# A change to a kernel

A Trainium2 kernel in raw Bass. Each change is traced through the code before it is run; then its result is given, and at the end why.

## The inputs

From the reference program:

~~~python
D_MODEL = 1024
BATCH = 1
SEQ = 512
DEPTH = 1
DEC_BATCH = 8
DEC_SEQ = 1
PAST_LEN = 4096
PAGE_SIZE = 128
SB_HEADS = 8
SB_HEAD_DIM = 64
SB_WIDTH = SB_HEADS * SB_HEAD_DIM
SB_BLOCK = 128
SB_BIAS_HI = -2.0
SB_BIAS_LO = -10.0
GLA_HEADS = 4
GLA_DK = 64
GLA_DV = 128
GLA_KW = GLA_HEADS * GLA_DK
GLA_VW = GLA_HEADS * GLA_DV
GLA_GATE_RANK = 16
GLA_GATE_TAU = 16.0
GLA_CHUNK = 64
PEER_HEADS = 8
PEER_N_KEYS = 128
PEER_N_EXPERTS = PEER_N_KEYS * PEER_N_KEYS
PEER_TOPK = 16
PEER_QDIM = 256
PEER_HALF = PEER_QDIM // 2
PEER_BLOCK = 256
PLE_DIM = 256
RMS_EPS = 1e-6
_IN_SIZES = (SB_WIDTH, SB_WIDTH, SB_WIDTH,
             GLA_KW, GLA_KW, GLA_VW, GLA_VW,
             GLA_GATE_RANK,
             D_MODEL, D_MODEL)
IN_COLS = sum(_IN_SIZES)
_IN_SPLITS = tuple(int(s) for s in np.cumsum(_IN_SIZES)[:-1])
kernel_name = 'hybrid_stickbreak_gla_peer_step'
~~~

The reference program's inputs, by name, type and shape:

~~~text
x_prompt: float32 [1, 512, 1024]
x_sample: float32 [8, 1, 1024]
p_prompt: float32 [1, 1, 512, 256]
p_sample: float32 [1, 8, 1, 256]
cache_k: float32 [1, 320, 128, 8, 64]
cache_v: float32 [1, 320, 128, 8, 64]
state_gla: float32 [1, 8, 4, 64, 128]
page_table: int32 [8, 32]
norm1_g: float32 [1, 1024]
w_in: float32 [1, 1024, 5136]
b_gate: float32 [1, 2, 1024]
qa_norm_g: float32 [1, 64]
ka_norm_g: float32 [1, 64]
sb_bias: float32 [1, 8]
w_alpha: float32 [1, 16, 256]
b_alpha: float32 [1, 256]
ob_norm_g: float32 [1, 128]
w_up_a: float32 [1, 512, 1024]
w_up_b: float32 [1, 512, 1024]
w_o: float32 [1, 1024, 1024]
norm2_g: float32 [1, 1024]
w_peer_q: float32 [1, 1024, 2048]
peer_sub_keys: float32 [1, 8, 2, 128, 128]
expert_u: float32 [1, 16384, 1024]
expert_v: float32 [1, 16384, 1024]
norm3_g: float32 [1, 1024]
w_ple: float32 [1, 256, 1024]
w_ple_gate: float32 [1, 1024, 1024]
~~~

## The kernel

This version passes the check below. Parts that the changes do not touch are left out, as marked.

~~~python
from contextlib import ExitStack
import numpy as np
import concourse.bass as bass
from concourse import mybir
F32 = mybir.dt.float32
U32 = mybir.dt.uint32
I32 = mybir.dt.int32
ALU = mybir.AluOpType
ACT = mybir.ActivationFunctionType
AX = mybir.AxisListType
P = 128
D = 1024
KD = D // P
SEQ = 512
NB = 8
# ... lines 16 to 22 left out
H = 8
HD = 64
# ... lines 25 to 30 left out
PAGES = 32
PAGE_ROW = H * HD
PAGE_COLS = 32
# ... lines 34 to 42 left out
QUAD = 4
K_QUADS = 3
RING_K = QUAD * K_QUADS
RING_V = 8
HALF_V = RING_V // 2
V_ROUNDS = PAGES // RING_V
V_EARLY = 5
V_FIRST = V_EARLY * PAGES
V_BANK = (7, 0, 0, 0, 2, 0, 2, 0)
V_NEXT = (False, True, True, True, True, True, False, False)
V_AFTER = {2: 2, 3: 3, 5: 4, 6: 5, 7: 6}
KEYS_BANK = (6, 1, 1, 1)
Z_BANKS = ((2, 3, 4), (5, 6, 7))
Y_BANK = 1
Z_PARTS = (((0, 0),), ((1, 0), (3, 384)), ((2, 0),))
Z_AT = {0: 0, 1: 512, 3: 896, 2: 1024}
Z_COLS = 1280
BEHIND_AT = {0: 512, 1: 768}
FOLD_AT = {1: 1, 4: 2}
PAGES_BESIDE = {0: 2, 1: 2, 3: 0, 2: 0}
# ... lines 63 to 70 stand in the diff
           5: ((6, 0), (6, 1)), 6: ((6, 2), (6, 3)), 7: ((6, 4), (6, 5))}
V_IN_PQ = {0: (6, 6), 1: (7, 0), 2: (7, 2), 3: (7, 4), 4: (7, 6)}
FOLD_WO = {2: 4, 6: 5}
FOLD_PQ = {3: 6, 5: 7}
FIRST_QUERIES, FIRST_LISTS = 10, 7
QUERIES_AT = ({-1: 9, 0: 10, 1: 11, 3: 12, 4: 13, 5: 14, 6: 15},
              {g: j for j, g in enumerate((49, 50, 51, 52, 55, 56, 57, 58, 61, 62, 63, 64, 67, 68, 69, 70))})
LISTS_AT = ({0: 7, 3: 8, 4: 9, 5: 10, 6: 11, 9: 12, 10: 13, 11: 14, 12: 15},
            {g + 3: j for g, j in QUERIES_AT[1].items()})
PAIRS_AT = {(0, 1): 1, (0, 2): 7, (0, 3): 13, (1, 0): 17, (1, 1): 23, (1, 2): 29, (1, 3): 35,
            (2, 0): 56, (2, 1): 62, (2, 2): 68, (2, 3): 74, (3, 0): 78, (3, 1): 82, (3, 2): 86, (3, 3): 90}
PASS_AT = 11
EMBED_AT = (76, 89, 102)
SAMPLE_ROUND = 16
SAMPLES_AT = 92
QUARTERS_STEP, EMBEDDINGS_STEP = 24, 24
# ... lines 87 to 95 left out
S_QA, S_KA, S_QB, S_KB, S_VA, S_VB, S_RB, S_GA, S_GB = 0, 4, 8, 10, 12, 16, 20, 24, 32
S_UP, S_WO, S_PQ, S_END = 40, 48, 56, 72
FRONT = (*range(S_QA, S_KA), *range(S_QB, S_VA), *range(S_VB, S_RB), *range(S_VA, S_VB), *range(S_KA, S_QB), *range(S_RB, S_GA))
# ... lines 99 to 119 left out
def _consts():
    i, j = np.arange(P)[:, None], np.arange(P)[None, :]
    pieces = [
        ("ident", i == j),
# ... lines 124 to 128 left out
        ("page_reset", np.broadcast_to(np.arange(512) % PAGES != 0, (P, 512))),
# ... lines 130 to 132 left out
        ("own_head", i[:, 0:1] % PAGE_COLS == np.arange(H)[None, :]),
# ... lines 134 to 141 left out
    at = 0
# ... lines 143 to 150 left out
        self.eng, self.own, self.count, self.last = eng, own, {}, None
    def also(self, op, *args, signal=None, **kw):
        sem = signal if signal is not None else self.own
        key = sem.name
        self.count[key] = self.count.get(key, 0) + 1
        op(*args, **kw).then_inc(sem, 1)
        self.last = (sem, self.count[key])
# ... lines 158 to 169 left out
def build(nc, A):
    with ExitStack() as ctx:
        COLS = 53200
        arena = ctx.enter_context(nc.sbuf_tensor("arena", [P, COLS], F32))
        bank = [ctx.enter_context(nc.psum_tensor(f"bank{i}", [P, 512], F32))[:, :] for i in range(8)]
# ... lines 175 to 178 left out
        kept, at = lay(0, [("consts", N_CONST), ("vecs", 32), ("wring", RING_W * 1024)])
# ... lines 180 to 196 left out
        front4, end4 = lay(zone4, [
            ("xT", 8 * T), ("zs", 2048), ("part", 1024), ("kring", RING_K * PAGE_ROW),
            ("vring", RING_V * PAGE_ROW), ("la", 2 * T), ("abT", T), ("pt", NB * PAGES), ("abw", KD * HP // 2), ("alw", 256),
# ... lines 200 to 202 left out
        assert back4["diag"][1] <= zone4 + NB * PAGE_ROW
# ... lines 204 to 209 left out
        def view(name):
            a, b = maps[name]
            return arena[:, a:b]
# ... lines 213 to 216 left out
        ident = cst("ident")
# ... lines 218 to 242 left out
        xT = view("xT").rearrange("p (m t) -> p m t", m=8)
        qbc = view("xT")[:, 0:NB * PAGE_ROW].rearrange("p (b c) -> p b c", b=NB)
# ... lines 245 to 255 left out
        q_rows, q_gain, q_dump = (view("part")[:, P * n:P * n + P] for n in range(3))
        q_root = view("part")[:, 3 * P:3 * P + 2]
        last_q_weights = view("zs")[:, 1024:2048]
        head_part = lambda u: slice(HD * u, HD * u + HD)
# ... lines 260 to 295 left out
        one_group = view("top")[:, QUARTER + P:QUARTER + P + PAGE_COLS]
# ... lines 297 to 306 left out
        both_halves = ((slice(0, HP), slice(HP, P)), (slice(HP, P), slice(0, HP)))
# ... lines 308 to 319 left out
            return xn2A[:, t] if t < 2 else xn2B[:, t - 2]
        h1_quarters = h1B[:, 2, 0:QUARTER]
        group = lambda q: slice(PAGE_COLS * q, PAGE_COLS * q + NB)
        chunk = lambda q: slice(QUARTER * q, QUARTER * q + QUARTER)
        def end_buffers(t):
            return (fin, xn3T, (2, 3), (0, 1)) if t == NT - 1 else (fin, xn3T, (4, 5), (6, 7))
        def gate_made(t, c2):
            return 4 * t + c2 + (4 if t == NT - 1 else 1)
        def embedding_made(t, c2):
            return 4 * t + c2 + (1 if t == NT - 1 else 3)
        def embedding_banks(t):
            return (4, 5) if t == NT - 1 else end_buffers(t)[2]
        def wo_bank(p, half, n):
            return 4 + 2 * half + n if p == 0 else ((4, 5, 6), (7, 4, 5))[half][n]
        scratch_s = nc.dram_tensor("scratch_scores", (NB, 16 * NKEYS), F32, kind="Internal").ap()
        scratch_v = nc.dram_tensor("scratch_best", (NB, 16 * TOPK), F32, kind="Internal").ap()
# ... lines 336 to 342 stand in the diff
        def tile_items(s, kind, j):
            for half in range(2):
                items.append((kind, j, half))
            ends[s] = len(items)
        for j in range(4):
            tile_items(S_QA + j, "qk", j)
        for j in range(2):
            tile_items(S_QB + j, "qkb", j)
        AB_ITEM = len(items)
        items += [("ab", 0, 0), ("ab", 0, 1)]
        for j in range(2, 4):
            tile_items(S_QB + j, "qkb", j)
        ALPHA_ITEM = len(items)
        items += [("alpha", m, half) for m in range(2) for half in range(2)]
        VB_ITEM = len(items)
        for s, kind in ((S_VB, "vb"), (S_VA, "va")):
            items += [(kind, t, 0) for t in range(5)]
# ... lines 360 to 375 left out
        sq_ready, mean1, std1, xn_ready = sem("sq_ready"), sem("mean1"), sem("std1"), sem("xn_ready")
        proj_ready, proj_taken, kstep = sem("proj_ready"), sem("proj_taken"), sem("kstep")
        qksq, qkmean, qkstd, qk_done = sem("qksq"), sem("qkmean"), sem("qkstd"), sem("qk_done")
        qb_ready, qb_taken, qb_landed, front_set = (sem(n) for n in ("qb_ready", "qb_taken", "qb_landed", "front_set"))
# ... lines 380 to 450 left out
        def _(sp):
            def stream(a, b):
                for n in range(a, b):
                    if n >= RING_W:
                        sp.wait_ge(*slot_free(n - RING_W))
                    sp.dma_start(wring[:, n % RING_W], A["w_stream"][stream_tile(n)]).then_inc(w_in_slot[n % RING_W], 16)
            for k in range(4):
                sp.dma_start(xT[:, 2 * k:2 * k + 2], A["xT"][:, 2 * k:2 * k + 2]).then_inc(x_landed[k], 16)
                if k == 0:
                    sp.dma_start(vecs[:, 0:N_VEC], A["vecs"]).then_inc(vecs_landed, 16)
            stream(0, 2)
            sp.dma_start(view("consts"), A["consts"][:, 0:N_CONST]).then_inc(consts_landed, 16)
            stream(2, 3)
            sp.dma_start(last_q_weights, A["w_stream"][S_QA + 3]).then_inc(qb_landed, 16)
            sp.wait_ge(front_set, 4)
            sp.dma_start(abw[:, :, 0:RANK], A["w_ab"]).then_inc(wab_landed, 16)
# ... lines 467 to 477 stand in the diff
            sp.wait_ge(table_landed, 16)
            read_numbers = {}
            def early_pages(first, end):
                for n in range(first, end):
                    if n % RING_V == 0:
                        read_numbers[n // RING_V] = page_numbers(mybir.EngineType.SP, n, RING_V)
                    page, s = read_numbers[n // RING_V][n % RING_V], n % RING_V
                    sp.wait_ge(v_free, n + 1)
                    sp.dma_start(vring[:, s, :], A["cache_v"][bass.ds(page, 1)].rearrange("a p n -> (a p) n")).then_inc(v_early[s], 16)
            early_pages(0, RING_V)
            stream(16, 21)
            sp.wait_ge(proj_taken, LATE_ITEM)
            sp.wait_ge(vs_taken, 2)
            sp.dma_start(A["new_v"][0:SEQ].rearrange("(t p) c -> p t c", p=P), vab[:, 0:NT, 0:512]).then_inc(out_done, 16)
            sp.dma_start(A["new_v"][SEQ:T], vab[0:NB, NT, 0:512]).then_inc(out_done, 16)
            sp.wait_ge(sc_ready, 4)
# ... lines 494 to 514 left out
            early_pages(6 * RING_V, 4 * PAGES + RING_V)
            for m in range(8):
                stream(gate_use(0, m, 0) + RING_W, gate_use(0, m, 0) + 2 * RING_W)
                if m == 0:
                    sp.wait_ge(y_ready, 4)
                    sp.wait_ge(out_done, 16 * 5)
                    sp.dma_start(g2, A["norm2_g"].partition_broadcast(P)).then_inc(second_landed, 16)
                    sp.dma_start(sk, A["sub_keysT"]).then_inc(second_landed, 16)
                elif 4 <= m < 7:
                    early_pages(4 * PAGES + (m - 3) * RING_V, 4 * PAGES + (m - 2) * RING_V)
# ... lines 525 to 528 left out
            def other_lists(t, pair):
# ... lines 530 to 532 left out
                slots = slice(PAIR_SLOTS * pair + (HEAD_SLOTS if t == pair == 0 else 0), PAIR_SLOTS * pair + PAIR_SLOTS)
# ... lines 534 to 536 left out
            def other_first_lists():
                slots = slice(0, HEAD_SLOTS)
# ... lines 539 to 542 left out
            sp.wait_ge(k_sum, K_QUADS + NB * PAGES // QUAD)
# ... lines 544 to 597 left out
            sp.dma_start(g3, A["norm3_g"].partition_broadcast(P)).then_inc(late_landed, 16)
# ... lines 599 to 621 left out
            for b in range(NB):
                w = P // NB
                sp.dma_start(sx[b * w:(b + 1) * w], scratch_x[b].partition_broadcast(w)).then_inc(sample_in, 16)
            put_rows(1)
            put_rows(2)
            for c2 in range(2):
                cols = slice(512 * c2, 512 * c2 + 512)
# ... lines 629 to 635 left out
        def _(pool):
# ... lines 637 to 646 left out
            for n in range(NB * PAGES // QUAD):
                if n % 2 == 0:
                    pages = page_numbers(mybir.EngineType.Pool, n * QUAD, 2 * QUAD)
                i = n % K_QUADS
                pool.wait_ge(k_sum, n + 1)
                for u in range(QUAD):
                    load_page(kring[:, QUAD * i + u], A["cache_k"], k_landed[i], pages[QUAD * (n % 2) + QUAD - 1 - u])
            following = page_numbers(mybir.EngineType.Pool, V_FIRST, RING_V)
            for i in range(V_FIRST // RING_V, NB * PAGES // RING_V):
                pages = following
                if i + 1 < NB * PAGES // RING_V:
                    following = page_numbers(mybir.EngineType.Pool, (i + 1) * RING_V, RING_V)
                for s in range(RING_V):
                    n = i * RING_V + s
                    slot, landed, _ = value_slot(n)
                    if n < V_FIRST + RING_K:
                        pool.wait_ge(k_sum, K_QUADS + NB * PAGES // QUAD)
# ... lines 664 to 670 left out
            for t in range(NT):
                for i in range(rounds_of(t)):
                    for s in ((0, 2, 4, 6, 1, 3, 5, 7) if t == i == 0 else range(RING_G)):
# ... lines 674 to 692 left out
                        if samples:
                            rows = sidx[:, s:s + 1]
                        else:
                            rows = (expert_sw[:, t % 2] if s % 2 else expert[:, t])[:, first_slot(t, i) + s:first_slot(t, i) + s + 1]
                        pool.indirect_dma_start(gring[:, s, :], None, A["experts"],
                                                bass.IndirectOffsetOnAxis(ap=rows, axis=0)).then_inc(g_landed[s], 16)
        @block.scalar
        def _(act):
            c = Steps(act, act_steps)
            A_ = nc.scalar.activation
            for k in range(0, KD, 2):
                act.wait_ge(x_landed[k // 2], 16)
                c.also(A_, qk[:, k], xT[:, k], ACT.Square, signal=sq_ready)
# ... lines 706 to 715 left out
            def take(i):
                kind, j, half = items[i]
# ... lines 718 to 720 left out
                if kind == "qk":
                    c.also(A_, qk[:, j, a:b], src, ACT.Copy, signal=proj_taken)
                elif kind == "ab":
                    c.also(A_, abT[:, a:b], src, ACT.Copy, signal=proj_taken)
                elif kind == "qkb":
                    c.also(A_, qkb[:, j, a:b], src, ACT.Copy, scale=(GDK ** -0.5 if j < 2 else 1.0), signal=proj_taken)
                elif kind == "alpha":
                    c.also(A_, la[:, j, a:b], src, ACT.Identity, bias=vecs[:, V_BA + j:V_BA + j + 1], signal=proj_taken)
                elif kind in ("va", "vb"):
                    o = 0 if kind == "va" else 512
                    out = vab[:, j, o:o + 512] if j < NT else vs_sums[kind == "va"]
                    c.also(A_, out, item_bank(i), ACT.Copy, signal=proj_taken)
# ... lines 733 to 735 left out
            def take_sample_rows(n):
                act.wait_ge(vs_ready, n + 1)
                o = (512, 0)[n]
                c.also(A_, vab[0:NB, NT, o:o + 512], bank[6 + n][0:NB, :], ACT.Copy, signal=vs_taken)
# ... lines 740 to 751 left out
                    c.also(A_, norm_buffers(j)[0][:, a:b], qk[:, j, a:b], ACT.Square, signal=qksq)
            def roots(j):
                for half, (a, b) in enumerate(HALVES):
                    act.wait_ge(qkmean, 2 * j + half + 1)
                    inverse_root(norm_buffers(j)[1][:, a:b], bank[6 + half][:, 0:HALF], qkstd)
            def key_root(j, half):
                a, b = HALVES[half]
                act.wait_ge(qkmean, 2 * j + half + 1)
                inverse_root(norm_buffers(j)[1][:, a:b], bank[6][:, 0:HALF], qkstd)
            def take_tile(i):
                take(i)
                take(i + 1)
            def sample_query_roots():
                act.wait_ge(qb_ready, 2)
                c.also(A_, q_gain, bank[5][:, P:2 * P], ACT.Copy)
                for u in range(2):
# ... lines 768 to 786 stand in the diff
            act.wait_ge(la_in, 1)
            c.then(A_, la_tmp, la_tmp, ACT.Exp, scale=-1.0)
            c.then(A_, la_tmp, la_tmp, ACT.Ln, bias=1.0, signal=gla_e)
            for t in range(2):
                take(VB_ITEM + t)
            flat = lambda x: x.rearrange("p m t -> p (m t)")
            act.wait_ge(la_in, 2)
            c.also(A_, flat(qt), flat(kt), ACT.Exp, scale=1.0 / TAU, signal=gla_e)
            c.then(A_, flat(kt), flat(kt), ACT.Exp, scale=-1.0 / TAU, signal=gla_e)
            c.also(A_, flat(kd), flat(kd), ACT.Exp, scale=1.0 / TAU, signal=gla_e)
            c.also(A_, flat(qe), flat(cum), ACT.Exp, scale=1.0 / TAU, signal=gla_e)
            c.also(A_, sample_decay, la[:, :, SEQ:T], ACT.Exp, scale=1.0 / TAU, signal=gla_e)
            for i in range(VB_ITEM + 2, VB_ITEM + 5):
                take(i)
            take_sample_rows(0)
            for i in range(VB_ITEM + 5, LATE_ITEM):
                take(i)
# ... lines 804 to 812 left out
            def take_v(b):
                act.wait_ge(v_done, b + 1)
                if V_NEXT[b]:
                    c.also(A_, v_cols[:, :, b], bank[V_BANK[b]][:, 0:4], ACT.Copy)
                    c.then(A_, bank[V_BANK[b]][:, :], cst("zero").to_broadcast([P, 512]), ACT.Copy, signal=v_taken)
                else:
                    c.also(A_, v_cols[:, :, b], bank[V_BANK[b]][:, 0:4], ACT.Copy, signal=v_taken)
            def take_rows(u):
                for par in range(2):
# ... lines 822 to 824 left out
                    c.also(A_, dst, src, ACT.Copy, signal=o_taken)
            late = lambda n: take(LATE_ITEM + n)
            for m in range(2):
                act.wait_ge(kd_tr, m + 1)
                c.also(A_, kdr[:, :, m, :], bank[m].rearrange("p (t c) -> p t c", t=NT), ACT.Copy, signal=kd_rows)
# ... lines 830 to 858 left out
            for par in range(2):
# ... lines 860 to 862 left out
                c.also(A_, dst, src, ACT.Copy, signal=o_taken)
# ... lines 864 to 911 left out
            for h in range(H):
# ... lines 913 to 919 left out
                if h % 2 == 1:
                    act.wait_ge(y_ready, h // 2 + 1)
                    c.also(A_, yaT[:, h // 2, 0:SEQ], bank[Y_BANK][:, :], ACT.Copy, signal=y_taken)
# ... lines 923 to 947 left out
            def x2_columns(t):
# ... lines 949 to 951 left out
                if t < NT:
                    for k2 in range(2):
                        act.wait_ge(x2t_ready, 2 * t + k2 + 1)
                        c.also(A_, xn2T[p][:, 4 * k2:4 * k2 + 4, col:col + P],
                               bank[4 + 2 * (t % 2) + k2].rearrange("p (k c) -> p k c", k=4), ACT.Copy, signal=x2t_taken)
                else:
                    act.wait_ge(x2t_ready, 2 * NT + 1)
                    c.also(A_, xn2T[p][:, :, col:col + NB], bank[4][:, 0:64].rearrange("p (k c) -> p k c", k=8), ACT.Copy, signal=x2t_taken)
            def take_queries(p, j):
# ... lines 961 to 966 left out
                c.also(A_, qp[:, j % 2, 0:b - a], bank[4 + j % 2][:, 0:b - a], ACT.Copy, signal=pq_taken)
            def take_scores(p, j):
# ... lines 969 to 975 left out
                last = A_(s_ring[:, j % RING_S, 0:2 * P], bank[6 + j % 2][:, 0:2 * P], ACT.Copy)
                if p == 1:
                    last = A_(s_ring[0:NB, j % RING_S, 2 * P:3 * P], bank[6 + j % 2][0:NB, 2 * P:3 * P], ACT.Copy)
# ... lines 979 to 1000 left out
            def softmax_exp(t, pair=0):
                act.wait_ge(soft_in, 4 * t + pair + 1)
                heads = slice(2 * pair + (t == pair == 0), 2 * pair + 2) if t < NT else slice(0, PH)
                c.also(A_, top[0:ROWS[t], 1, heads], top[0:ROWS[t], 1, heads], ACT.Exp, signal=soft_e)
            for j in range(FIRST_QUERIES):
                if j in FOLD_PQ:
                    take_v(FOLD_PQ[j])
                if j == 5:
                    c.settle()
                    c.also(A_, yaT[:, :, SEQ:T], v_cols, ACT.Copy, signal=y_taken)
# ... lines 1011 to 1024 left out
            def x3_half(t, c2):
# ... lines 1026 to 1028 left out
                c.also(A_, columns[:, 4 * c2:4 * c2 + 4, 0:R],
                       bank[banks[c2]][:, 0:4 * R].rearrange("p (k c) -> p k c", k=4), ACT.Copy, signal=x3t_taken)
# ... lines 1031 to 1033 left out
            def ple_sigmoid_half(t, c2):
                R = ROWS[t]
                rows, _, _, banks = end_buffers(t)
# ... lines 1037 to 1039 left out
                c.also(A_, rows[0:R, 512 * c2:512 * c2 + 512], bank[banks[c2]][0:R, :], ACT.Sigmoid, scale=rstd2[0:R, 5 + t:6 + t], signal=ple_sig)
# ... lines 1041 to 1078 left out
            def slot_weights(t, i, g):
                n = t * 64 + i * 4 + g + 1
                two = slice(2 * g, 2 * g + 2)
# ... lines 1082 to 1085 left out
                for s in (2 * g, 2 * g + 1):
                    slot = first_slot(t, i) + s
                    weight = sgate[:, s:s + 1] if samples else (gate_sw[:, t % 2] if s % 2 else gate[:, t])[:, slot:slot + 1]
                    last = A_(coef[:, s:s + 1], weight, ACT.Copy, scale=act_g[:, s:s + 1])
# ... lines 1090 to 1092 left out
                for s in (2 * g, 2 * g + 1):
                    rows, mask = (diag[:, s, 0:NB], cst("sample_of")) if samples else (diag[:, s], cst("ident64"))
                    last = A_(rows, mask, ACT.Copy, scale=coef[:, s:s + 1])
# ... lines 1096 to 1126 left out
            c.also(A_, x3_quarters, bank[6][:, QUARTER:2 * QUARTER], ACT.Copy, signal=x3t_taken)
# ... lines 1128 to 1134 left out
        def _(dve):
# ... lines 1136 to 1139 left out
            for k in range(1, KD, 2):
                dve.wait_ge(x_landed[k // 2], 16)
                c.also(V.tensor_tensor, qk[:, k], xT[:, k], xT[:, k], ALU.mult, signal=sq_dve)
# ... lines 1143 to 1145 left out
            for k in range(KD):
                c.also(V.scalar_tensor_tensor, out=xn[:, k], in0=xT[:, k], scalar=vecs[:, V_G1 + k:V_G1 + k + 1], in1=rstd,
                       op0=ALU.mult, op1=ALU.mult, signal=xn_ready)
            dve.wait_ge(front_set, 5)
            c.then(V.tensor_copy, xs_pad[:, :, 0:NB], xn[:, :, SEQ:T], signal=xn_ready)
            dve.wait_ge(consts_landed, 16)
            c.also(V.tensor_scalar, vecs[:, V_QG:V_QG + 1], vecs[:, V_QG:V_QG + 1], HD ** -0.5, None, ALU.mult, signal=qb_ready)
            dve.sem_inc(k_sum, K_QUADS)
            dve.wait_ge(qb_taken, 1)
            for u in range(2):
                c.also(V.scalar_tensor_tensor, out=q_rows[:, head_part(u)], in0=bank[5][:, head_part(u)], scalar=q_root[:, u:u + 1],
                       in1=q_gain[:, head_part(u)], op0=ALU.mult, op1=ALU.mult, signal=xn_ready if u else None)
            def head_norm(j):
                gain = V_QG if j < 4 else V_KG
                dve.wait_ge(qkstd, 2 * (j + 1))
                std = qa_std[:, j] if j < 4 else ob_tmp[:, (j - 4) % 3]
                c.then(V.scalar_tensor_tensor, out=qk[:, j], in0=qk[:, j], scalar=vecs[:, gain:gain + 1], in1=std,
                       op0=ALU.mult, op1=ALU.mult, signal=qk_done)
            z4 = zs.rearrange("p (b h g) -> p b g h", b=NB, h=H)
# ... lines 1165 to 1170 stand in the diff
            def sum_heads(n):
                i, b, first = n % K_QUADS, n // (PAGES // QUAD), PAGES - QUAD - QUAD * (n % (PAGES // QUAD))
                dve.wait_ge(k_mul, n + 1)
                V.tensor_reduce(z4[:, b:b + 1, first:first + QUAD, :].rearrange("p a c h -> p (a c) h"),
                                kring[:, QUAD * i:QUAD * i + QUAD].rearrange("p u (h d) -> p u h d", d=HD), AX.X, ALU.add).then_inc(k_sum, 1)
            def keys(steps):
                for step in range(key_steps[0], key_steps[0] + steps):
                    if step % 2 == 0:
                        multiply_keys(step // 2)
                    else:
                        sum_heads(step // 2)
                key_steps[0] += steps
            def two_samples(q):
                return zs[:, 512 * q:512 * q + 512]
            def scores_bias(q):
                dve.wait_ge(k_sum, K_QUADS + 2 * PAGES // QUAD * (q + 1))
# ... lines 1187 to 1189 left out
                brow = bias_row.rearrange("p (b h g) -> p b h g", b=1, g=1).to_broadcast([P, 2, H, PAGES])
                c.also(V.tensor_tensor, zb3, zb3, brow, ALU.add)
                c.then(absolute, part_l, two_samples(q), signal=zb_ready)
            def scores_softplus(q):
                dve.wait_ge(dec_l, q + 1)
                c.also(V.scalar_tensor_tensor, out=part_l, in0=two_samples(q), scalar=0.0, in1=part_l, op0=ALU.max, op1=ALU.add)
                c.then(V.tensor_tensor_scan, part_sum, cst("page_reset"), part_l, 0.0, ALU.mult, ALU.add, signal=dec_sp)
            def scores_argument(q):
                dve.wait_ge(dec_z, q + 1)
                c.also(V.tensor_tensor, two_samples(q), two_samples(q), bank[KEYS_BANK[q]][:, :], ALU.add, signal=dec_arg)
            def own_heads(b):
                if b < V_EARLY:
                    dve.wait_ge(v_free, RING_V + (b + 1) * PAGES)
                else:
                    dve.wait_ge(v_wide_free, (b - V_EARLY + 1) * PAGES)
                if b >= 2:
                    dve.wait_ge(v_done, b - 1)
# ... lines 1207 to 1217 stand in the diff
            dve.wait_ge(wab_landed, 96)
            laf = view("la")
            dve.wait_ge(proj_taken, VB_ITEM)
            c.then(absolute, la_tmp, laf, signal=la_in)
            keys(2)
            dve.wait_ge(gla_e, 1)
            dve.wait_ge(reset_landed, 16)
            c.also(V.scalar_tensor_tensor, out=laf, in0=laf, scalar=0.0, in1=la_tmp, op0=ALU.min, op1=ALU.subtract)
            c.settle()
            for m in range(2):
                c.also(V.tensor_tensor_scan, cum[:, m], chunk_reset, la[:, m, 0:SEQ], 0.0, ALU.mult, ALU.add)
            c.settle()
            chunks = lambda x: x.rearrange("p m (c i) -> p (m c) i", i=CHUNK)
            ch = chunks(cum)
            c.also(V.tensor_tensor, chunks(kt), ch, ch[:, :, CHUNK // 2 - 1:CHUNK // 2].to_broadcast([P, 2 * NCH, CHUNK]), ALU.subtract)
            c.also(V.tensor_tensor, chunks(kd), ch[:, :, CHUNK - 1:CHUNK].to_broadcast([P, 2 * NCH, CHUNK]), ch, ALU.subtract, signal=la_in)
            keys(4)
# ... lines 1235 to 1241 left out
            keys(12)
            mask4 = cst("gla_mask").rearrange("p (a c) -> p a c", a=1).to_broadcast([P, 4, P])
# ... lines 1244 to 1258 left out
            def sample_state(b):
                dve.wait_ge(vb_ready, b + 1)
                for par in range(2):
                    rows = slice(64 * par, 64 * par + 64)
                    for m in range(2):
                        v_b = bank[b % 2][rows, (2 * m + par) * GDV:(2 * m + par + 1) * GDV]
                        last = V.scalar_tensor_tensor(out=sstate[rows, b, m], in0=v_b, scalar=qkb[rows, 2 + m, SEQ + b:SEQ + b + 1],
                                                      in1=sstate[rows, b, m], op0=ALU.mult, op1=ALU.add)
                last.then_inc(vb_taken, 1)
            gla_masks(0)
            keys(1)
            gla_states(0)
            keys(4)
            scores_bias(0)
            keys(1)
            scores_softplus(0)
            keys(1)
            gla_masks(1)
            scores_argument(0)
            keys(1)
            head_norm(4)
            gla_states(1)
            head_norm(5)
            keys(5)
            head_norm(6)
            dve.wait_ge(state_landed, 16)
            dec = sample_decay.rearrange("p m (b o) -> p b m o", o=1).to_broadcast([P, NB, 2, GDV])
            c.then(V.tensor_tensor, sstate, sstate, dec, ALU.mult)
            head_norm(7)
            sample_state(0)
            for b in range(1, NB):
                keys(1)
                sample_state(b)
# ... lines 1292 to 1298 stand in the diff
                c.also(V.scalar_tensor_tensor, out=srb[:, h, a:b], in0=ob[:, h, a:b], scalar=vecs[:, V_OG:V_OG + 1], in1=srb[:, h, a:b],
                       op0=ALU.mult, op1=ALU.mult)
                c.also(V.scalar_tensor_tensor, out=srb[:, h, a2:b2], in0=ob[:, h, a2:b2], scalar=vecs[:, V_OG:V_OG + 1],
                       in1=ob_tmp[:, h % 3, a2:b2], op0=ALU.mult, op1=ALU.mult)
                c.then(V.tensor_tensor, srb[:, h, a:b], srb[:, h, a:b], ob_tmp[:, h % 3, a:b], ALU.mult, signal=yb_ready)
            for h in range(GH):
                ob_norm(h)
                keys(2)
            keys(3)
            scores_bias(1)
            for h in range(H):
                at = 2 * Z_COLS * (h % 2)
                logits, soft = tmp[:, at:at + Z_COLS], tmp[:, at + Z_COLS:at + 2 * Z_COLS]
                keys(1)
                dve.wait_ge(att_l, 7 * (h + 1))
                c.also(V.tensor_tensor, soft, logits, soft, ALU.add, signal=att_sp)
                behind_1, behind_0 = logits[:, BEHIND_AT[1]:BEHIND_AT[1] + P], logits[:, BEHIND_AT[0]:BEHIND_AT[0] + 2 * P]
# ... lines 1316 to 1318 left out
                if h == 0:
                    scores_softplus(1)
                    keys(1)
# ... lines 1322 to 1324 left out
                keys(HEAD_KEYS[h] - (2 if h == 0 else 1))
# ... lines 1326 to 1350 left out
            def two_best(values, best, where, done=None):
                for part in range(2):
                    pick = slice(8 * part, 8 * part + 8)
# ... lines 1354 to 1368 left out
            FIRST_HALF, LAST_HALF, ALL = slice(0, PH // 2), slice(PH // 2, PH), slice(0, PH)
            def select_lists(t, heads):
                R = ROWS[t]
                s4 = v16[t][0:R].rearrange("p (h c) k -> p h c k", c=2)[:, heads]
                slots = slice(heads.start % 4, heads.start % 4 + heads.stop - heads.start)
                c4 = cand[0:R, slots].rearrange("p h (i j) -> p h i j", i=TOPK)
                wide = [R, heads.stop - heads.start, TOPK, TOPK]
                s1 = s4[:, :, 0].rearrange("p h (k o) -> p h k o", o=1).to_broadcast(wide)
                s2 = s4[:, :, 1].rearrange("p h (o k) -> p h o k", o=1).to_broadcast(wide)
# ... lines 1378 to 1382 left out
            def select_places(t, heads, done):
                R = ROWS[t]
                c.settle()
                best = top[0:R, 0, heads, 0:1].to_broadcast([R, heads.stop - heads.start, TOPK])
# ... lines 1387 to 1389 left out
                lists = slice(2 * heads.start, 2 * heads.stop)
# ... lines 1391 to 1394 left out
            def select_keys(t, part, heads):
# ... lines 1396 to 1398 left out
                iota = cst("iota16")[0:R].rearrange("p (a b j) -> p a b j", a=1, b=1).to_broadcast(wide)
                c.settle()
                place = top[0:R, 5 + part, heads].rearrange("p h (k o) -> p h k o", o=1).to_broadcast(wide)
                keys_of = i16f[0:R].rearrange("p (h c) (o k) -> p h c o k", c=2, o=1)[:, heads, part].to_broadcast(wide)
# ... lines 1403 to 1405 left out
            def select_end(t, heads, exped, done):
                R, each = ROWS[t], heads.stop - heads.start
                slots = slice(TOPK * heads.start, TOPK * heads.stop)
# ... lines 1409 to 1415 left out
                c.then(V.tensor_tensor, gate[0:R, t, slots].rearrange("p (h k) -> p h k", h=each), top[0:R, 1, heads],
                       den[0:R, heads].rearrange("p (h o) -> p h o", o=1).to_broadcast([R, each, TOPK]), ALU.mult, signal=done)
            def select_pair(t, pair, end):
                heads = slice(2 * pair, 2 * pair + 2)
# ... lines 1420 to 1427 left out
            def select_first(h):
                heads = slice(h, h + 1)
# ... lines 1430 to 1435 left out
            def select_samples(n):
                if n in (0, 2):
                    select_lists(NT, FIRST_HALF if n == 0 else LAST_HALF)
                if n < 4:
                    select_best(NT, slice(2 * n, 2 * n + 2))
# ... lines 1441 to 1447 left out
            for m in range(8):
                keys(GATE_KEYS[m])
# ... lines 1450 to 1490 left out
            def embed(t):
                R = ROWS[t]
                rows, _, banks, _ = end_buffers(t)
                dve.wait_ge(ple_sig, 2 * (t + 1))
                for c2 in range(2):
                    dve.wait_ge(ple_ready, embedding_made(t, c2))
                    ff = rows[0:R, 512 * c2:512 * c2 + 512]
                    c.also(V.tensor_tensor, ff, ff, bank[banks[c2]][0:R, :], ALU.mult)
                c.then(V.tensor_tensor, h1row(t)[0:R], h1row(t)[0:R], rows[0:R], ALU.add, signal=y_out)
# ... lines 1500 to 1543 left out
            def quarter_tables():
                c.also(V.tensor_tensor, one_group, cst("ident64")[:, 0:PAGE_COLS], cst("ident64")[:, PAGE_COLS:HP], ALU.add)
                for q in range(4):
                    rows = slice(PAGE_COLS * q, PAGE_COLS * q + PAGE_COLS)
                    c.also(V.tensor_copy, g3_quarters[rows], g3[rows, chunk(q)])
                c.then(V.tensor_copy, same_token.rearrange("p (q t) -> p q t", q=4),
                       one_group.rearrange("p (q t) -> p q t", q=1).to_broadcast([P, 4, PAGE_COLS]), signal=quarters_set)
# ... lines 1551 to 1566 left out
            last_cols = (slice(0, 512), slice(512, D))
# ... lines 1568 to 1601 left out
        def _(pe):
            mm, tr = nc.tensor.matmul, nc.tensor.transpose
            wide = lambda name: cst(name).to_broadcast([P, P])
            pe.wait_ge(front_set, 2)
            for k in range(KD):
                pe.wait_ge(sq_dve if k % 2 else sq_ready, k // 2 + 1)
                for half, (a, b) in enumerate(HALVES):
                    last = mm(bank[6 + half][:, 0:HALF], mean_column.to_broadcast([P, P]), qk[:, k, a:b], start=(k == 0), stop=(k == KD - 1))
# ... lines 1610 to 1624 left out
            def project_half(s, half, cols=None):
                w = weights(FRONT.index(s)).rearrange("p (k c) -> p k c", k=KD)
                a, b = cols or HALVES[half]
                out = item(made_items[0])[:, 0:b - a]
                made_items[0] += 1
                for k in range(KD):
                    if s == S_QA and half == 0:
                        pe.wait_ge(xn_ready, k + 1)
                    last = mm(out, w[:, k], xn[:, k, a:b], start=(k == 0), stop=(k == KD - 1))
                last.then_inc(proj_ready, 1)
            def project(s):
                for half in range(2):
                    project_half(s, half)
            def head_means(j):
                pe.wait_ge(qksq, 2 * (j + 1))
                if j >= 1:
                    pe.wait_ge(qkstd, 2 * j)
                if j == 4:
                    pe.wait_ge(qb_taken, 1)
                sq = qa_sq[:, j % 2] if j < 4 else ob_tmp[:, (j - 4) % 3]
                for half, (a, b) in enumerate(HALVES):
                    mm(bank[6 + half][:, 0:HALF], cst("mean_head"), sq[:, a:b], start=True, stop=True).then_inc(qkmean, 1)
            def key_mean(j, half):
                a, b = HALVES[half]
                pe.wait_ge(qksq, 2 * (j + 1))
                pe.wait_ge(qkstd, 2 * j + half)
                mm(bank[6][:, 0:HALF], cst("mean_head"), ob_tmp[:, (j - 4) % 3, a:b], start=True, stop=True).then_inc(qkmean, 1)
            def sample_queries():
                pe.wait_ge(qb_ready, 1)
                mm(bank[5][:, P:2 * P], vecs[:, V_QG:V_QG + 1].to_broadcast([P, P]), ident, start=True, stop=True)
                pe.wait_ge(xn_ready, KD + 1)
                pe.wait_ge(qb_landed, 16)
                tiles = [(weights(j) if j < 3 else last_q_weights).rearrange("p (k c) -> p k c", k=KD) for j in range(4)]
                for k in range(KD):
                    for j in range(4):
# ... lines 1660 to 1678 stand in the diff
                made_items[0] += 1
                for k in range(KD):
                    rows = slice(32 * (k % 4), 32 * (k % 4) + 32)
                    last = mm(out[rows], abw[:, k], xn[:, k, a:b], start=(k < 4), stop=(k >= 4), skip_group_check=True)
                last.then_inc(proj_ready, 1)
            for j in range(2, 4):
                project(S_QB + j)
            pe.wait_ge(proj_taken, AB_ITEM + 2)
            for m in range(2):
                for a, b in HALVES:
                    mm(item(made_items[0])[:, 0:HALF], alw[:, m * P:m * P + P], abT[:, a:b], start=True, stop=True).then_inc(proj_ready, 1)
                    made_items[0] += 1
            def fold_samples(n):
                i = VB_ITEM + 5 * n + 4
                pe.wait_ge(proj_taken, i + 1)
                if n == 0:
                    pe.wait_ge(qb_taken, 1)
                    pe.wait_ge(qkstd, 8)
                mm(bank[6 + n][0:NB, :], cst("own_head"), vs_sums[n], start=True, stop=True).then_inc(vs_ready, 1)
            pe.wait_ge(xn_ready, KD + 1)
            for s0 in (S_VB, S_VA):
                for q in range(4):
# ... lines 1701 to 1708 left out
                    if q % 2 == 1:
                        out = item(made_items[0] + NT) if q == 1 else bank[(made_items[0] + NT) % 6]
                        for k in range(2 * q - 2, 2 * q + 2):
                            rows = slice(32 * (k % 4), 32 * (k % 4) + 32)
                            wk = weights(FRONT.index(s0 + k // 2)).rearrange("p (k c) -> p k c", k=2)[:, k % 2]
                            last = mm(out[rows], xs_pad[:, k], wk, start=(k < 4), stop=(k >= 4), skip_group_check=True)
# ... lines 1715 to 1721 left out
            def later_keys(q):
                pe.wait_ge(dec_sp, q + 1)
                late = lambda x: x.rearrange("p (r g) -> p r g", g=PAGES)
                out = bank[KEYS_BANK[q]][:, :]
                mm(out, cst("neg_tri"), part_l, start=True, stop=True)
                mm(late(out)[:, :, 1:PAGES], wide("neg_one"), late(part_sum)[:, :, 0:PAGES - 1],
                   start=False, stop=True, skip_group_check=True).then_inc(dec_z, 1)
            w4 = zs.rearrange("p (b h g) -> p b g h", b=NB, h=H)
            zrow = cst("zero").to_broadcast([P, 512])
            def v_page(b, n, group):
                slot, landed, count = value_slot(b * PAGES + n)
                pe.wait_ge(landed, count)
                at = PAGE_COLS * group
                mm(bank[V_BANK[b]][at:at + H, :], w4[:, b, PAGES - 1 - n], slot, start=False, stop=True,
# ... lines 1736 to 1755 left out
            for m in range(2):
                for t in range(NT):
                    last = tr(bank[m][:, t * P:t * P + P], kd[:, m, t * P:t * P + P], ident)
# ... lines 1759 to 1761 left out
            qrow = lambda par: slice(64 * par, 64 * par + 64)
            def gla_scores(u):
                if u == 1:
                    pe.wait_ge(o_taken, 2)
                for tt in range(2):
                    for m in range(2):
                        t = slice((2 * u + tt) * P, (2 * u + tt) * P + P)
# ... lines 1769 to 1773 left out
            def gla_updates(u):
# ... lines 1775 to 1777 left out
                for tt in range(2):
                    for m in range(2):
                        for c2 in range(2):
                            for par in range(2):
                                t = 2 * u + tt
                                h = 2 * m + par
                                rows = qrow(c2)
                                last = mm(bank[c2][qrow(par), (2 * tt + m) * P:(2 * tt + m) * P + P],
                                          kdr[rows, t, m, 64 * par:64 * par + 64], vab[rows, t, 512 + h * P:512 + h * P + P],
# ... lines 1787 to 1805 left out
            def late(n):
                if n < 8:
                    project_half(S_KA + n // 2, n % 2)
                else:
                    project_half(S_RB + n - 8, 0, PASS_COLS[0])
            def sample_values(b):
# ... lines 1812 to 1816 left out
                mm(bank[b % 2][:, :], ident[0:NB, b:b + 1].to_broadcast([NB, P]), vab[0:NB, NT, 512:1024], start=True, stop=True).then_inc(vb_ready, 1)
# ... lines 1818 to 1829 left out
            pe.wait_ge(qkstd, 10)
# ... lines 1831 to 1875 left out
            def head_scores(h):
                m, rows = h // 2, qrow(h % 2)
                for j, parts in enumerate(Z_PARTS):
                    for n, col in parts:
                        mm(bank[Z_BANKS[h % 2][j]][:, col:col + SEQ - P * n], qk[rows, 4 + m, n * P:n * P + P], qk[rows, m, n * P:SEQ],
                           start=(col == 0), stop=True, skip_group_check=True)
                    blocks = bank[Z_BANKS[h % 2][j]].rearrange("p (a c) -> p a c", c=P)[:, 0:3 * len(parts) - 2:3]
                    mask = cst("neg_mask").rearrange("p (a c) -> p a c", a=1).to_broadcast([P, len(parts), P])
                    mm(blocks, ident, mask, start=False, stop=True, skip_group_check=True).then_inc(z_ready, 1)
# ... lines 1885 to 1997 left out
            def x2_transposes(t):
# ... lines 1999 to 2003 left out
                for k in range(KD):
# ... lines 2005 to 2008 left out
                    last = tr(out[:, col:col + R], xn2row(t)[0:R, k * P:k * P + P], ident[0:R, 0:R])
# ... lines 2010 to 2064 left out
            def x3_transposes(t):
# ... lines 2066 to 2070 left out
                for k in range(KD):
                    if k == 4 and t == NT - 1:
                        pe.wait_ge(xn3_ready, 2 * t + 2)
                    last = tr(bank[banks[k // 4]][:, (k % 4) * R:(k % 4) * R + R], xn2row(t)[0:R, k * P:k * P + P], ident[0:R, 0:R])
# ... lines 2075 to 2094 left out
            def expert_values(g, start=False):
                for c2 in range(2):
                    cols = slice(D + 512 * c2, D + 512 * c2 + 512)
                    for s in (2 * g, 2 * g + 1):
                        for r in range(2):
                            rows, out = both_halves[r] if s % 2 else (both_halves[r][0], both_halves[r][0])
                            last = mm(bank[2 * r + c2][out, :], diag[rows, s], gring[rows, s, cols],
# ... lines 2102 to 2116 left out
            def sample_gate():
                pe.wait_ge(xn3_ready, 2 * NT + 2)
                for n in range(2):
                    last = tr(bank[6][:, QUARTER + n * P:QUARTER + n * P + P], xn3_quarters[:, n * P:n * P + P], ident)
# ... lines 2121 to 2124 left out
                for n in range(2):
                    for r in range(4):
                        columns = x3_quarters[:, n * P + PAGE_COLS * r:n * P + PAGE_COLS * r + NB]
# ... lines 2128 to 2185 left out
def kernel(x_prompt, x_sample, p_prompt, p_sample, cache_k, cache_v, state_gla, page_table, norm1_g, w_in, b_gate,
# ... lines 2187 to 2212 left out
    feeds = {
        "consts": _consts(),
        "vecs": vecs,
        "xT": by_feature(x),
# ... lines 2217 to 2221 left out
        "cache_k": n(cache_k)[0].reshape(-1, P, PAGE_ROW),
        "cache_v": n(cache_v)[0].reshape(-1, P, PAGE_ROW),
# ... lines 2224 to 2236 left out
    for name, a in feeds.items():
        arrays[name + "_in"] = np.ascontiguousarray(a)
        aps[name] = nc.dram_tensor(name + "_in", a.shape, mybir.dt.from_np(a.dtype), kind="ExternalInput").ap()
    for name, shape in outs.items():
        aps[name] = nc.dram_tensor(name + "_out", shape, F32, kind="ExternalOutput").ap()
# ... lines 2242 to 2246 left out
    sp = r["gla_prompt_out"].reshape(2, GDK, 2, GDV).transpose(2, 0, 1, 3).reshape(1, 1, GH, GDK, GDV)
# ... lines 2248 to 2250 left out
~~~

## The check

Each version is built for the chip and then run in the instruction-level simulator with its race detector on. The run must end, and the outputs must be finite and agree with the reference within bounds. A version can fail by a data race, a semaphore race, a deadlock, NaN or inf, wrong values, a read of memory that it has not written, or a refusal by the build. The simulator fills memory that was never written with NaN and refuses most reads of bytes that still belong to an earlier tile.

## Change 1, to the kernel above

~~~diff
--- before.py
+++ after.py
@@ -63,8 +63,9 @@
 HALF_HD = 32
 V_IN_HEADS = (((1, 7),), ((2, 0), (2, 1), (2, 2)), ((2, 3), (2, 4)), ((2, 5), (2, 6), (2, 7)), ((3, 0), (3, 1)),
               ((3, 2), (3, 3)), ((3, 4), (3, 5)), ((3, 6), (3, 7)))
-HEAD_KEYS = (4, 4, 4, 3, 3, 3, 3, 2)
-EARLY_KEYS = (2, 3, 3, 13)
+HEAD_KEYS = (4, 3, 3, 3, 3, 3, 3, 2)
+FIRST_KEYS = 6
+EARLY_KEYS = (3, 3, 3, 11)
 GATE_KEYS = (4, 4, 4, 4, 4, 4, 2, 0)
 V_IN_GATES = {4: ((4, 0), (4, 1)), 5: ((4, 2), (4, 3)), 6: ((4, 4), (4, 5)), 7: ((4, 6), (4, 7))}
 V_IN_WO = {0: ((5, 0),), 1: ((5, 1), (5, 2)), 2: ((5, 3), (5, 4)), 3: ((5, 5), (5, 6)), 4: ((5, 7),),
@@ -336,7 +337,6 @@
         scratch_i = nc.dram_tensor("scratch_places", (NB, 16 * TOPK), U32, kind="Internal").ap()
         scratch_e = nc.dram_tensor("scratch_expert", (NB, SEL), U32, kind="Internal").ap()
         scratch_g = nc.dram_tensor("scratch_gate", (NB, SEL), F32, kind="Internal").ap()
-        scratch_q = nc.dram_tensor("scratch_q", (NB, PAGE_ROW), F32, kind="Internal").ap()
         scratch_x = nc.dram_tensor("scratch_x", (NB, D), F32, kind="Internal").ap()
         items = []
         ends = {}
@@ -467,11 +467,7 @@
             for g in range(4):
                 sp.dma_start(alw[32 * g:32 * g + RANK], A["w_alpha"]).then_inc(wab_landed, 16)
             sp.dma_start(bias_row, A["sb_bias"].partition_broadcast(P)).then_inc(wab_landed, 16)
-            sp.wait_ge(xn_ready, KD + 2)
-            for j in range(4):
-                sp.dma_start(scratch_q[:, P * j:P * j + P], q_rows[PAGE_COLS * j:PAGE_COLS * j + NB]).then_inc(qb_landed, 16)
-            sp.wait_ge(qb_landed, 16 + 64)
-            sp.dma_start(view("xT")[:, 0:NB * PAGE_ROW], scratch_q.rearrange("b c -> (b c)").partition_broadcast(P)).then_inc(qb_landed, 16)
+            sp.wait_ge(qb_ready, 2)
             stream(3, 8)
             sp.dma_start(chunk_reset, A["consts"][:, N_CONST:N_CONST + SEQ]).then_inc(reset_landed, 16)
             stream(8, 16)
@@ -768,19 +764,30 @@
                     c.also(A_, q_dump[:, head_part(u)], bank[5][:, head_part(u)], ACT.Square, accum_out=q_root[:, u:u + 1])
                 c.then(A_, q_root, q_root, ACT.Ln, bias=eps_column, scale=1.0 / HD)
                 c.then(A_, q_root, q_root, ACT.Exp, scale=-0.5, signal=qb_taken)
+            def spread_queries(b):
+                act.wait_ge(qb_ready, 3 + b)
+                c.also(A_, qbc[:, b], bank[6 + b % 2][:, :], ACT.Copy, signal=qb_taken)
             act.wait_ge(xn_ready, KD)
             for j in range(4):
                 take(2 * j)
                 if j == 0:
                     sample_query_roots()
+                elif j == 3:
+                    roots(0)
                 take(2 * j + 1)
                 squares(j)
-                if j >= 1:
-                    roots(j - 1)
+                if j < 3:
+                    spread_queries(2 * j)
+                    spread_queries(2 * j + 1)
+                if j == 3:
+                    roots(1)
             take_tile(8)
-            roots(3)
+            roots(2)
             take(10)
             take(11)
+            roots(3)
+            for b in range(6, NB):
+                spread_queries(b)
             take_tile(AB_ITEM)
             for i in range(AB_ITEM + 2, VB_ITEM):
                 take(i)
@@ -1165,6 +1172,8 @@
             key_steps = [0]
             def multiply_keys(n):
                 i, b = n % K_QUADS, n // (PAGES // QUAD)
+                if n % (PAGES // QUAD) == 0:
+                    dve.wait_ge(qb_taken, b + 2)
                 dve.wait_ge(k_landed[i], 16 * QUAD * (n // K_QUADS + 1))
                 four = kring[:, QUAD * i:QUAD * i + QUAD]
                 V.tensor_tensor(four, four, qbc[:, b:b + 1, :].to_broadcast([P, QUAD, PAGE_ROW]), ALU.mult).then_inc(k_mul, 1)
@@ -1207,11 +1216,10 @@
                 own = cst("own_head").rearrange("p (h o) -> p h o", o=1).to_broadcast([P, H, HD])
                 by_head = lambda x: x.rearrange("p (h d) -> p h d", d=HD)
                 c.also(V.tensor_tensor, by_head(v_own[b % 2]), by_head(bank[V_BANK[b]][:, :]), own, ALU.mult, signal=v_masked)
+            keys(FIRST_KEYS)
             for j in range(4):
                 head_norm(j)
-                if j == 0:
-                    dve.wait_ge(qb_landed, 16 + 64 + 16)
-                elif j == 3:
+                if j == 3:
                     c.settle()
                     dve.sem_inc(v_free, RING_V)
                 keys(EARLY_KEYS[j])
@@ -1292,7 +1300,7 @@
             dve.wait_ge(vb_taken, NB)
             dve.sem_inc(ss_ready, 1)
             own_heads(0)
-            keys(6)
+            keys(3)
             def ob_norm(h):
                 dve.wait_ge(ob_std, 2 * (h + 1))
                 (a, b), (a2, b2) = PASS_COLS
@@ -1660,19 +1668,36 @@
                         last = mm(bank[5][PAGE_COLS * j:PAGE_COLS * j + PAGE_COLS, 0:P], xs_pad[:, k], tiles[j][:, k],
                                   start=(k == 0), stop=(k == KD - 1), skip_group_check=True)
                 last.then_inc(qb_ready, 1)
+            def spread_query(b):
+                if b < 2:
+                    pe.wait_ge(xn_ready, KD + 2)
+                else:
+                    pe.wait_ge(qb_taken, b)
+                for j in range(4):
+                    rows = slice(PAGE_COLS * j, PAGE_COLS * j + NB)
+                    last = mm(bank[6 + b % 2][:, P * j:P * j + P], ident[rows, PAGE_COLS * j + b:PAGE_COLS * j + b + 1].to_broadcast([NB, P]),
+                              q_rows[rows], start=True, stop=True)
+                last.then_inc(qb_ready, 1)
             for j in range(4):
                 project_half(S_QA + j, 0)
                 if j == 0:
                     sample_queries()
-                elif j == 2:
-                    pe.wait_ge(xn_ready, KD + 2)
+                elif j == 3:
+                    head_means(0)
                 project_half(S_QA + j, 1)
-                if j >= 1:
-                    head_means(j - 1)
-            project(S_QB)
-            head_means(3)
+                if j < 3:
+                    spread_query(2 * j)
+                    spread_query(2 * j + 1)
+            head_means(1)
+            project_half(S_QB, 0)
+            project_half(S_QB, 1)
+            head_means(2)
             project_half(S_QB + 1, 0)
             project_half(S_QB + 1, 1)
+            head_means(3)
+            pe.wait_ge(qkstd, 8)
+            for b in range(6, NB):
+                spread_query(b)
             pe.wait_ge(wab_landed, 96)
             for a, b in HALVES:
                 out = item(made_items[0])[:, 0:HALF]
~~~

### Trace

1. The diff, hunk by hunk.
   - Key counts: `HEAD_KEYS`, new `FIRST_KEYS = 6`, `EARLY_KEYS`; later `keys(6)` becomes `keys(3)`.
   - `scratch_q` (DRAM) is removed.
   - SP: five DMAs and their waits on `xn_ready` and `qb_landed` are removed; `sp.wait_ge(qb_ready, 2)` comes in.
   - ACT: new `spread_queries(b)` copies `bank[6 + b % 2]` to `qbc[:, b]` and raises `qb_taken`. `roots(0)` to `roots(3)` move later.
   - DVE: `multiply_keys` waits `qb_taken >= b + 2` at each new sample; `keys(FIRST_KEYS)` stands ahead of the head norms; the `qb_landed` wait goes.
   - PE: new `spread_query(b)` writes banks 6 and 7 by four matmuls and raises `qb_ready`. `head_means(0)` to `head_means(3)` move later; spreads 6 and 7 follow `head_means(3)`.

2. Key counts. Up to the end of the heads, old: 2+3+3+13 = 21, then 6, then 4+4+4+3+3+3+3+2 = 26, total 53. New: 6+3+3+3+11 = 26, then 3, then 4+3+3+3+3+3+3+2 = 24, total 53. The other `keys` calls are untouched. The totals agree.

3. Semaphore values. `qb_ready`: DVE's scaling of the query gain gives 1. PE waits for 1, and `sample_queries` gives 2. Spreads 0..7 give 3..10, so `act.wait_ge(qb_ready, 3 + b)` names spread b. `qb_taken`: the root gives 1 and the copies give 2..9, so DVE's `b + 2` names the copy of sample b. The increments come in a forced order: DVE's comes first, because PE waits for it, and the rest are PE's own. No wait can be met by a different increment.

4. Operand values. `q_rows` is [128, 128], and DVE writes both halves from `bank[5]`. The second half raises `xn_ready` to KD + 2, which spreads 0 and 1 wait for. For j = 3 the rows are 96..103 and the identity column is 96 + b, so the output row is `q_rows[96 + b]` on all 128 partitions, at columns 384..511. The layout is right. Each matmul has `start=True`; by the Trainium skill's PSUM page that clears bits and not data, so the earlier column ranges survive. The destination `qbc` lies over `xT`, whose last readers (the xn products) finish before `xn_ready` reaches KD + 2. That write is ordered.

5. The four matmuls of one spread take K rows at partitions 0, 32, 64 and 96, and so sit in four different row tiles, yet all write all quadrants of one bank. The Trainium skill's PSUM page says different row tiles may not access the same bank at the same time, and that two such writes into one bank and quadrant raise `PSUM_COLLISION`. No wait stands between the four. This is a real hazard on the chip; whether the simulator models it does not follow from the code.

6. Is there a cycle? PE order: item 0, sample queries, item 1, spreads 0 and 1, items 2 and 3, spreads 2 and 3, items 4 and 5, spreads 4 and 5, item 6, `head_means(0)`, item 7, `head_means(1)`, items 8 and 9, `head_means(2)`, items 10 and 11, `head_means(3)`, spreads 6 and 7. ACT order: take 0, `sample_query_roots`, take 1, squares(0), copies 0 and 1, and likewise (without the sample roots) up to copies 4 and 5; then take 6, roots(0), take 7, squares(3), roots(1), takes 8 and 9, roots(2), takes 10 and 11, roots(3), copies 6 and 7. `head_means(1)` needs `qkstd` 2 from roots(0), which needs only `head_means(0)`. `head_means(2)` needs 4 from roots(1), and `head_means(3)` needs 6 from roots(2). Each is already fed. DVE's first six key steps need only `qb_taken` 2 and landed pages. No cycle shows in the printed lines.

7. Reuse of banks 6 and 7 between spreads. Spread 2 waits `qb_taken` 2, which is copy 0 of bank 6; spread 3 waits 3, copy 1 of bank 7. Spread 5 waits 5, copy 3. Spreads 6 and 7 wait `qkstd` 8, the last root reads. These close.

8. What of `head_means(0)` after spreads 4 and 5? It writes `bank[6 + half][:, 0:HALF]`, banks 6 and 7. Its only wait is `pe.wait_ge(qksq, 2 * (j + 1))`, that is 2, met by squares(0). ACT runs squares(0) even before copy 0. Copies 4 and 5, which read banks 6 and 7, raise `qb_taken` to 6 and 7, and nothing in `head_means` asks for those (the `qb_taken` line is for j == 4 and asks for 1).

9. Could `project_half(S_QA + 3, 0)`, which stands between them, supply the order through the unprinted `item`? It makes item 6. Before it finishes, `proj_taken` can be at most 6, from takes 0..5, and take 5 precedes copy 4 on ACT. No `proj_taken` value available there implies copies 4 and 5. Weight waits depend on SP, which waits `qb_ready` 2 and none of the copies. `qb_taken` reached only 1 in the kernel before the change, so an unchanged line cannot wait for 6 or 7. No printed wait orders the write by PE and the read by ACT, and both banks are shared by two engines. If PE gets ahead, samples 4 and 5 take means in place of queries.

10. The moved `head_means` also bears on the squares buffer. PE reads `sq = qa_sq[:, j % 2]`, so `head_means(0)` and `head_means(2)` share slot 0. Before, ACT ran roots(0) (waiting `qkmean` 2) ahead of squares(2), so slot 0 had been read. Now squares(2) runs in iteration 2, while `head_means(0)` comes on PE after item 6. The body of `squares` is partly left out. If it has no wait of its own, squares(2) overwrites slot 0 with nothing ordering it against the read by `head_means(0)`: a second race, and wrong norms for tile 0. If it does wait for `qkmean` 2, ACT holds copies 4 and 5 back until PE has overwritten bank 6, which makes step 8 worse. PE itself still advances there, because spread 5 needs only copy 3.

11. Later uses: `fold_samples(0)` writes bank 6 after `proj_taken` VB_ITEM + 5. Those takes follow copies 6 and 7 on ACT, whose queue the Trainium skill calls strict FIFO. That closes.

12. Weighing. The pair of copies 4 and 5 against `head_means(0)` on banks 6 and 7 is unordered by the printed waits, and the `qa_sq` slot is a likely second, with the row-tile writes a third. In the printed lines nothing orders any of them. Wrong values would be their consequence, but the race detector should meet the pair first. The forecast is a data race.

Verdict before the run: it fails with a data race (chance of passing: 4 in 100).

### Result

The version failed with a data race.

~~~text
PsumBankConflict: PSUM bank conflict (core 0): PE WRITE(bank6) and the earlier PE WRITE(bank6) both use PSUM bank 6, partitions 0-31, and nothing orders them: the earlier instruction is PE instruction #66 and engine PE is only synchronized with PE instructions through #57. PSUM collision: two Tensor Engine matmuls from different row tiles (stationary operands at SBUF partitions 0 and 32, tiling mode 32x128) write the same PSUM bank quadrant (partitions 0-127 and 0-127) without ordering. The PE array runs different row tiles of one tiling mode concurrently; on trn2 this is NRT error 1004 (PSUM_COLLISION) at 4 or more fp32 columns per matmul and silently wrong sums at 1-2 columns.
Prior Instruction I-13202 :  PE Matmult wait:S[xn_ready]>=10 out=[dt.float32@bank6_set:[[512, 128], [1, 128]]] in=[dt.float32@arena_set+39358:[[53200, 8], [1, 128]], dt.float32@arena_set:[[53200, 8], [0, 128]]] start_tensor_calc=True stop_tensor_calc=True tile_size=(32, 128) tile_position=(0, 0) 
Current Instruction I-13203 :  PE Matmult out=[dt.float32@bank6_set+128:[[512, 128], [1, 128]]] in=[dt.float32@arena_set+1741758:[[53200, 8], [1, 128]], dt.float32@arena_set+1702432:[[53200, 8], [0, 128]]] start_tensor_calc=True stop_tensor_calc=True tile_size=(32, 128) tile_position=(32, 0) 
~~~

## Trying a fix

Step 5 found it: I-13202 and I-13203 are the j = 0 and j = 1 matmuls of `spread_query(0)`, row tiles 0 and 32, both into bank6. One full-height row tile cures it. Steps 8 and 10 need `qb_taken` 7 and later `squares(2)`; `squares(3)` likewise follows `roots(1)`.

~~~diff
--- before.py
+++ after.py
@@ -775,6 +775,8 @@
                 elif j == 3:
                     roots(0)
+                    squares(2)
                 take(2 * j + 1)
-                squares(j)
+                if j < 2:
+                    squares(j)
                 if j < 3:
                     spread_queries(2 * j)
@@ -782,4 +784,5 @@
                 if j == 3:
                     roots(1)
+                    squares(3)
             take_tile(8)
             roots(2)
@@ -1675,7 +1678,6 @@
                     pe.wait_ge(qb_taken, b)
                 for j in range(4):
-                    rows = slice(PAGE_COLS * j, PAGE_COLS * j + NB)
-                    last = mm(bank[6 + b % 2][:, P * j:P * j + P], ident[rows, PAGE_COLS * j + b:PAGE_COLS * j + b + 1].to_broadcast([NB, P]),
-                              q_rows[rows], start=True, stop=True)
+                    last = mm(bank[6 + b % 2][:, P * j:P * j + P], ident[:, PAGE_COLS * j + b:PAGE_COLS * j + b + 1].to_broadcast([P, P]),
+                              q_rows, start=True, stop=True)
                 last.then_inc(qb_ready, 1)
             for j in range(4):
@@ -1684,4 +1686,5 @@
                     sample_queries()
                 elif j == 3:
+                    pe.wait_ge(qb_taken, 7)
                     head_means(0)
                 project_half(S_QA + j, 1)
~~~

All four matmuls now share one row tile, copies 4 and 5 precede `head_means(0)`, and each squares slot is rewritten only after its mean is read. No new wait closes a cycle, and the order of `qksq` is kept. The full-height product needs finite padding rows in `q_rows`, likely because `bank[5]` is written on all 128 partitions from `xs_pad`. The early key steps and left-out lines remain the main risk; a pass is more likely than not. Chance of passing: 77 in 100.

The patched version passed the check.

The run confirms that the patched version passes; it was not run on a chip. The patch cures the fault: the four matmuls of a spread share one row tile and queue order suffices. It gives up the 8-row operands, and `squares(2)` and `squares(3)` start later. No run tested the `qb_taken` wait or the moved squares alone. The squares hunks rest on the left-out body of `squares`, and finite padding rows on the left-out filling of `xs_pad`.

## Why change 1 failed

The deciding rule is in the message and on the Trainium skill's PSUM page: different row tiles may not access one PSUM bank at the same time. Neither PE queue order nor disjoint columns separates them.

Before the change PE had no such matmuls: DMAs through `scratch_q` spread the rows.

A chip would be harmed: with 128 fp32 columns per matmul, the message gives error 1004 at 4 or more.

The trace in hindsight. The forecast of a data race was right, but step 12 ranked the causes wrongly. Step 5 had the real pair and left open "whether the simulator models it", which the message settles. Step 12 made "the row-tile writes a third" and said the detector "should meet the pair first", meaning copies 4 and 5 against `head_means(0)`. The reported pair lies inside spread 0, long before.

The fault of steps 8 and 9 was never reported, because the run stopped earlier. That `head_means(0)` does not wait for copies 4 and 5 follows from the printed waits, and the patched version closes it; whether the pair is unordered or only in the wrong order rests on the left-out body of `squares`. Step 10 rested on the left-out body of `squares`, and no run decided it. The patched version puts `squares(2)` after `roots(0)` and `squares(3)` after `roots(1)`, which orders both slots whether or not that body waits.

To carry over. When small-K matmuls take operands at different 32-partition starts, check that no two row tiles of one tiling mode write the same PSUM bank and quadrant without a wait or an explicit drain between them. Disjoint columns and PE queue order do not separate them.
